# A change to a kernel

A Trainium2 kernel in raw Bass. Each change is traced through the code before it is run; then its result is given, and at the end why.

## The inputs

From the reference program:

~~~python
D_MODEL = 1024
BATCH = 1
SEQ = 256
DEPTH = 2
MEM_LEN = 256
D_FF = 2816
LN_EPS = 1e-5
RMS_EPS = 1e-6
ROPE_THETA = 10000.0
DEEPNORM_ALPHA = (2 * DEPTH) ** 0.25
DEEPNORM_BETA = (8 * DEPTH) ** -0.25
Q_BLOCK = 128
NEG_INF = -1e30
N_BRANCHES = 4
GMLP_CHUNK = 128
GMLP_GROUPS = 4
GMLP_WIDTH = 512
GMLP_GROUP_DIM = GMLP_WIDTH // GMLP_GROUPS
CONV_WIDTH = 512
CONV_K = 3
MLA_HEADS = 8
MLA_Q_RANK = 256
MLA_KV_RANK = 128
MLA_NOPE = 64
MLA_ROPE = 32
MLA_V = 64
NSA_HEADS = 8
NSA_KV_GROUPS = 2
NSA_HPG = NSA_HEADS // NSA_KV_GROUPS
NSA_DIM = 64
NSA_KV_WIDTH = NSA_KV_GROUPS * NSA_DIM
CMP_BLOCK = 32
CMP_STRIDE = 16
SLC_BLOCK = 64
SLC_TOPK = 8
WINDOW = 512
XATTN_HEADS = 4
XATTN_DIM = 128
IN_SPLITS = (GMLP_WIDTH, GMLP_WIDTH,
             CONV_WIDTH, CONV_WIDTH, CONV_WIDTH,
             MLA_Q_RANK, MLA_KV_RANK, MLA_ROPE,
             NSA_HEADS * NSA_DIM) + (NSA_KV_WIDTH,) * 6 + (NSA_HEADS * 3,) + (D_MODEL,) * N_BRANCHES
IN_WIDTH = sum(IN_SPLITS)
def setup_inputs(seed=0):
    out = dict(first_inputs(seed))
    for name, value in second_inputs(seed + 1).items():
        if name != "x":
            out[name + "_2"] = value
    return out
def setup_inputs(seed=0):
    import zlib
    import numpy as np
    out = dict(_drawn_inputs(seed))
    spreads = {}
    factors = {'b_in': 5.232,
     'gmlp_ln_g': 8.0,
     'gmlp_ln_b': 8.0,
     'gmlp_bs': 8.0,
     'mla_qnorm_g': 8.0,
     'mla_kvnorm_g': 8.0,
     'nsa_pe_k': 25.384,
     'nsa_pe_v': 8.0,
     'ple_norm_2': 14.339,
     'gla_gate_bias_2': 3.507,
     'gla_head_norm_2': 3.908,
     'lru_conv_b_2': 3.083,
     'lru_ba_2': 64.0,
     'lru_bx_2': 42.167,
     'hgrn_lb_logits_2': 8.0,
     'hgrn_head_norm_2': 2.842}
    for name, (base, spread) in spreads.items():
        noise = np.random.default_rng([zlib.crc32(name.encode()), seed]).standard_normal(out[name].shape)
        drawn = base * np.exp(spread * noise) if base else spread * noise
        out[name] = __import__('jax').numpy.asarray(drawn.astype(out[name].dtype))
    for name, factor in factors.items():
        out[name] = (out[name] * factor).astype(out[name].dtype)
    return out
~~~

## The kernel

This version passes the check below. Parts that the changes do not touch are left out, as marked.

~~~python
from contextlib import ExitStack
import numpy as np
import concourse.bass as bass
from concourse import mybir
P = 128
F32 = mybir.dt.float32
F32R = mybir.dt.float32r
BF16 = mybir.dt.bfloat16
ACT = mybir.ActivationFunctionType
ALU = mybir.AluOpType
AX = mybir.AxisListType
D = 1024
T = 256
DC = D // P
# ... lines 15 to 23 left out
Z_CC, Z_CH, Z_CB, Z_U, Z_N = 18, 22, 26, 30, 34
# ... lines 25 to 36 left out
def aside_number(stage, name):
    if stage == "gla":
        return DEPTH * len(ASIDE) + ASIDE_GLA.index(name)
    if stage == "hgrn":
        return DEPTH * len(ASIDE) + len(ASIDE_GLA) + ASIDE_HGRN.index(name)
    return stage * len(ASIDE) + ASIDE.index(name)
# ... lines 43 to 49 stand in the diff
             + 4 + 4 + 4 + 4)
    second = 2 * ffn + DC + 2
    mix0 = 17 + 4 + 1 + DC
    mix1 = 8 + 8 + 8 + 8 + DC
    return DEPTH * first + DEPTH * second + mix0 + mix1
# ... lines 55 to 117 left out
    after = (p[None] > p[:, None]) * NEG
# ... lines 119 to 141 left out
def build_program(nc, stream, small, table, masks, mix_w, mix_b, wcmp, x_in, mem_in, p_in, out):
# ... lines 143 to 146 left out
    with ctx:
        def sb(name, shape, dt=F32):
            return ctx.enter_context(nc.sbuf_tensor(name, shape, dt))
        def sem(name):
            return ctx.enter_context(nc.semaphore(name))
# ... lines 152 to 155 left out
        XH = sb("XH", [P, DC, T], F32R)
        XL = sb("XL", [P, DC, T], F32R)
        W8 = sb("W8", [P, DC, T])
        M = sb("M", [P, DC, T])
        Z = sb("Z", [P, Z_N, T])
        G = sb("G", [P, 2, DC, T])
        BH = sb("BH", [P, DC, T], F32R)
        BL = sb("BL", [P, DC, T], F32R)
        O = sb("O", [P, 4, T])
# ... lines 165 to 171 left out
        IDB = sb("IDB", [P, P], BF16)
        ZB = sb("ZB", [P, 512], BF16)
        WS = sb("WS", [P, 4, P])
        S1 = sb("S1", [P, T])
# ... lines 176 to 182 stand in the diff
        nm = sb("nm", [P, 2, 2])
        ls = sb("ls", [P, 2, 2])
        rl = sb("rl", [P, 2, 2])
        KC = sb("KC", [P, 2, CMP])
# ... lines 187 to 190 left out
        LC = sb("LC", [P, 5, 4])
        Y = ctx.enter_context(nc.psum_tensor("Y", [P, 4, 512], F32))
        R = ctx.enter_context(nc.psum_tensor("R", [P, RING, 512], F32))
        raw_landed = [sem(f"raw_landed{i}") for i in range(RAW)]
        hi_done, lo_done, block_begun = sem("hi_done"), sem("lo_done"), sem("block_begun")
        chunk_ready = sem("chunk_ready")
        bank_taken = [sem(f"bank_taken{i}") for i in range(RING)]
        small_landed, x_landed, wcmp_landed = sem("small_landed"), [sem("x_landed0"), sem("x_landed1")], sem("wcmp_landed")
        lb_shifted, lb_exp, stored_ready = sem("lb_shifted"), sem("lb_exp"), sem("stored_ready")
        mix_landed, in_landed = sem("mix_landed"), sem("in_landed")
        p_split = sem("p_split")
# ... lines 202 to 208 stand in the diff
        outs_scaled, outs_hi, outs_split = sem("outs_scaled"), sem("outs_hi"), sem("outs_split")
        act_step, dve_step = sem("act_step"), sem("dve_step")
        dve_act, dve_pe, act_dve, act_pe = sem("dve_act"), sem("dve_pe"), sem("act_dve"), sem("act_pe")
        scores_ready, pt_ready, o_ready, o_taken, y_ready = (sem("scores_ready"), sem("pt_ready"), sem("o_ready"),
                                                             sem("o_taken"), sem("y_ready"))
        out_stored, pool_const = sem("out_stored"), sem("pool_const")
        aside_ready, aside_taken = sem("aside_ready"), [sem(f"aside_taken{i}") for i in range(4)]
        lat_sq, lat_rstd, lat_scaled, lat_hi, lat_split = (sem("lat_sq"), sem("lat_rstd"), sem("lat_scaled"), sem("lat_hi"),
                                                           sem("lat_split"))
        v_centred, v_sq, v_rstd, v_normed = (sem("v_centred"), sem("v_sq"), sem("v_rstd"), sem("v_normed"))
        cx_built, kc_copied, vc_copied, kc_roped, q_roped = (sem("cx_built"), sem("kc_copied"), sem("vc_copied"),
                                                             sem("kc_roped"), sem("q_roped"))
        place_built, q_up, kv_up, ws_masked = sem("place_built"), sem("q_up"), sem("kv_up"), sem("ws_masked")
        cs_shifted, cs_exp, cmp_done = sem("cs_shifted"), sem("cs_exp"), sem("cmp_done")
        conv_split, us_split = sem("conv_split"), sem("us_split")
        def col(name, i=0, k=1):
            a = cols[name][0]
            return SM[:, a + i:a + i + k]
# ... lines 227 to 241 left out
        flat = lambda v: v.rearrange("p a t -> p (a t)")
        ROOTS_G = [(S2, S3), (flat(G[:, 0, 0:2, :]), flat(G[:, 0, 2:4, :]))]
# ... lines 244 to 259 left out
        def _(sp):
# ... lines 261 to 275 left out
                sp.dma_start(raw[:, n % RAW, :], stream[n]).then_inc(raw_landed[n % RAW], 16)
        @block.gpsimd
        def _(pool):
            pool.memset(ZB[:, :], 0.0).then_inc(pool_const, 1)
# ... lines 280 to 285 stand in the diff
                pool.tensor_tensor(wl[:, s, 512:], raw[:, r, 512:], wh[:, s, 512:].bitcast(F32), ALU.subtract).then_inc(lo_done, 1)
            trips = NB // BODY
            with pool.Fori(0, trips) as it:
# ... lines 289 to 295 left out
        def _(pe):
            t = Tally()
            t.n.update(block=0, chunk=0)
            def claim():
                m = t.n["chunk"]
                t.up("chunk")
                b = m % RING
                if m >= RING:
                    pe.wait_ge(bank_taken[b], t.value(("round", b)))
                t.up(("round", b))
                return R[:, b, :]
            def weights():
                n = t.n["block"]
                pe.wait_ge(lo_done, t.up("block"))
                return n % SPLIT
            def three(o, w, hi, lo, start, stop, begins=False, end=None):
                i = pe.matmul(o, wh[w], hi, start=start, stop=False, skip_group_check=True)
                if begins:
                    i.then_inc(block_begun, 1)
                pe.matmul(o, wh[w], lo, start=False, stop=False, skip_group_check=True)
                i = pe.matmul(o, wl[w], hi, start=False, stop=stop, skip_group_check=True)
                if end is not None:
                    i.then_inc(end, 1)
            def dense(hi, lo, k_tiles=DC, ready=None):
                s = weights()
                for j in range(8 // k_tiles):
                    o = claim()
                    for k in range(k_tiles):
                        if ready is not None and j == 0:
                            ready(k)
                        a = (j * k_tiles + k) * P
                        three(o[:, 0:T], (slice(None), s, slice(a, a + P)), hi[:, k, :], lo[:, k, :], k == 0,
                              k == k_tiles - 1, begins=j == 0 and k == 0, end=chunk_ready if k == k_tiles - 1 else None)
            def together(n, hi, lo, ready):
# ... lines 330 to 333 left out
                for k in range(DC):
                    ready(k)
                    for j, (s, o) in enumerate(zip(slots, outs)):
# ... lines 337 to 344 left out
                        if k == DC - 1:
                            i.then_inc(chunk_ready, 1)
            def tokens_major(hi, lo, per=2, tiles=DC, between=None):
                o = [claim(), claim()]
                for b in range(tiles // per):
                    s = weights()
                    for kk in range(per):
                        k = b * per + kk
                        for tt in range(TT):
# ... lines 354 to 361 left out
                            if last:
                                i.then_inc(chunk_ready, 1)
# ... lines 364 to 373 left out
            def spare_of(stage, name):
                n = aside_number(stage, name)
                if n >= 4:
                    pe.wait_ge(aside_taken[n % 4], n // 4)
                return Y[:, n % 4, :]
            def copied_of(stage, name):
                n = aside_number(stage, name)
                pe.wait_ge(aside_taken[n % 4], n // 4 + 1)
            def need(s, k=1):
                pe.wait_ge(s, t.up(s, k))
# ... lines 384 to 386 left out
            def ffn(ready):
# ... lines 388 to 392 left out
                def down(f, end=None):
                    from_dve()
                    s = weights()
                    for c in range(DC):
                        three(Y[:, c // 2, (c % 2) * T:(c % 2) * T + T], (slice(None), s, slice(c * P, c * P + P)),
                              HH[:, f % 2, :], HL[:, f % 2, :], False, False, begins=c == 0,
                              end=end if c % 2 == 1 else None)
# ... lines 400 to 409 left out
            def stats(n, wait):
                o = claim()
                for c in range(n[0]):
                    wait(c)
                    i = pe.matmul(o[:, 0:T], ONES, n[1](c), start=c == 0, stop=c == n[0] - 1, skip_group_check=True)
                i.then_inc(chunk_ready, 1)
            def norm(n, src, mean, wait=None, centring=None, scaling=None):
                if mean:
                    stats((n, src), wait)
# ... lines 419 to 513 left out
            def mixer(l):
                base = t.n["chunk"]
                def evicted(c):
                    m = z_chunk(base, c)
                    pe.wait_ge(bank_taken[m % RING], m // RING + 1)
# ... lines 519 to 551 left out
                def up():
# ... lines 553 to 556 left out
                    for j in range(4):
                        three(claim()[:, 0:T], (slice(None), s, slice(j * P, j * P + P)), BH[:, 2, :], BL[:, 2, :], True, True,
                              begins=j == 0, end=chunk_ready)
                    for tt in range(TT):
# ... lines 561 to 564 left out
                        pe.matmul(o, h, wl[sl], start=False, stop=True).then_inc(chunk_ready, 1)
# ... lines 566 to 641 left out
                for b in range(4):
                    pe.wait_ge(aside_taken[b], ((l + 1) * len(ASIDE) - b + 3) // 4)
# ... lines 644 to 672 left out
            def gla():
# ... lines 674 to 676 left out
                def evicted(m):
                    pe.wait_ge(bank_taken[(base + m) % RING], (base + m) // RING + 1)
                together(3, XH, XL, split_ready)
                for _ in range(3):
                    dense(XH, XL)
                evicted(c["lr"])
                gu, o = cols["gate_up"][0], spare("gate")
                for j in range(2):
# ... lines 685 to 691 stand in the diff
                        o = spare("kt")
                        for j in range(2):
                            for tt in range(TT):
                                a = (tt * 2 + j) * P
# ... lines 696 to 708 stand in the diff
                kv = [spare("kv0"), spare("kv1")]
                for m in range(2):
                    for h in range(4):
                        for r in range(2):
                            a, d, w = slice(64 * r, 64 * r + 64), slice(64 * (h % 2), 64 * (h % 2) + 64), m * T + (h // 2) * P
                            i = pe.matmul(kv[r][d, w:w + P], KT[a, m, h * 64:h * 64 + 64], V[a, m, h * P:h * P + P], start=True,
                                          stop=True, skip_group_check=True)
                            if m == 1 and h == 3:
# ... lines 717 to 723 stand in the diff
                for j in range(2):
                    for n in range(4):
                        for r in range(2):
                            d, w = slice(64 * r, 64 * r + 64), j * T + n * 64
# ... lines 728 to 731 left out
                dense(XH, XL)
                dense(XH, XL)
                for j in range(2):
# ... lines 735 to 742 stand in the diff
                    dense(BH, BL)
                return first
            def hgrn():
                base = t.n["chunk"]
                spare = lambda name: spare_of("hgrn", name)
                def evicted(m):
                    pe.wait_ge(bank_taken[(base + m) % RING], (base + m) // RING + 1)
                KT = G[:, 0, :, :].rearrange("p (j a) t -> p j (a t)", j=4)
# ... lines 751 to 820 left out
                evicted(9)
                evicted(11)
                outer(0)
                for c in range(16):
                    dense(XH, XL)
                    aside(c)
                first = t.n["chunk"]
                together(3, BH, BL, piece_ready)
# ... lines 829 to 835 stand in the diff
            from_act()
            for l in range(DEPTH):
                norm(DC, xs, True, lambda c: from_dve())
                first = mixer(l)
                from_dve()
                dense(BH, BL)
                def mem_keys():
                    dense(BH, BL)
# ... lines 844 to 872 left out
        def _(act):
            t = Tally()
            t.n.update(hi=0, chunk=0, begun=1)
            def split_next():
                n = t.n["hi"]
                if t.it is None and n >= NB:
                    return
                act.wait_ge(raw_landed[n % RAW], t.up(("raw", n % RAW), 16))
                if n >= SPLIT:
                    act.wait_ge(block_begun, t.up("begun"))
                t.up("hi")
                act.activation(wh[:, n % SPLIT, :], raw[:, n % RAW, :], ACT.Copy).then_inc(hi_done, 1)
            def step(i):
                i.then_inc(act_step, 1)
                act.wait_ge(act_step, t.up(act_step))
# ... lines 888 to 895 left out
            def chunk():
                m = t.n["chunk"]
                act.wait_ge(chunk_ready, t.up("chunk"))
                t.up(("round", m % RING))
                return m, R[:, m % RING, :]
# ... lines 901 to 905 left out
            def take(i, m, wait=True):
                i.then_inc(bank_taken[m % RING], 1)
                if wait:
                    act.wait_ge(bank_taken[m % RING], t.value(("round", m % RING)))
            def ready_of(stage, name):
                n = aside_number(stage, name)
                act.wait_ge(aside_ready, n + 1)
                return Y[:, n % 4, :]
            def took_of(i, stage, name):
                i.then_inc(aside_taken[aside_number(stage, name) % 4], 1)
            def need(s, k=1):
                act.wait_ge(s, t.up(s, k))
            def roots(stage, j, buffers):
                o = ready_of(stage, f"ss{j}")
                v, y = buffers[j % 2]
                step(act.activation(v[:, 0:512], o, ACT.Ln, scale=1.0 / 128 if stage == "gla" else 1.0 / 512, bias=EPS[:, 1:2]))
                act.activation(y[:, 0:512], v[:, 0:512], ACT.Exp, scale=-0.5).then_inc(o_rstd, 1)
# ... lines 923 to 968 left out
            def softmax(u, a):
# ... lines 970 to 972 left out
                for tt in range(TT):
                    i = act.activation(PR[:, b, cuts[tt]:cuts[tt + 1]], S[:, cuts[tt]:cuts[tt + 1]], ACT.Exp, scale=a["scale"],
                                       bias=nm[:, b, tt:tt + 1], accum_out=ls[:, b, tt:tt + 1])
# ... lines 976 to 998 left out
            def plain(dst, scale=1.0, wait=False):
                m, o = chunk()
                take(act.activation(dst, o[:, 0:T], ACT.Copy, scale=scale), m, wait)
            def mixer(l):
                def z(c):
                    split_next()
                    m, o = chunk()
                    take(act.activation(Z[:, c, :], o[:, 0:T], ACT.Identity, bias=col(f"b_in{l}", c)), m, wait=False)
                base = t.n["chunk"]
                def evicted(c):
                    m = z_chunk(base, c)
                    act.wait_ge(bank_taken[m % RING], m // RING + 1)
                ready = lambda name: ready_of(l, name)
                took = lambda i, name: took_of(i, l, name)
                def root(name, at, scale, eps, sem_):
                    o = ready(name)
                    step(act.activation(S2[:, at:at + T], o[:, 0:T], ACT.Ln, scale=scale, bias=EPS[:, eps:eps + 1]))
                    act.activation(S3[:, at:at + T], S2[:, at:at + T], ACT.Exp, scale=-0.5).then_inc(sem_, 1)
                def up():
# ... lines 1018 to 1020 left out
                    for j in range(4):
                        m, o = chunk()
                        act.activation(KM[0:64, 2 * j, :], o[0:64, 0:T], ACT.Copy)
                        take(act.activation(KM[64:128, 2 * j + 1, :], o[64:128, 0:T], ACT.Copy), m, wait=False)
                    for tt in range(TT):
                        m, o = chunk()
                        take(act.activation(VM[:, tt, :], o, ACT.Copy), m, wait=False)
                    o = ready("place")
                    act.activation(KM[64:128, 0:8:2, :], o[64:128, 0:T].unsqueeze(1).to_broadcast([64, 4, T]),
                                   ACT.Copy).then_inc(kv_up, 1)
                    took(act.activation(KM[0:64, 1:8:2, :], o[0:64, 0:T].unsqueeze(1).to_broadcast([64, 4, T]), ACT.Copy), "place")
                def aside(c):
# ... lines 1033 to 1040 left out
                    if c == 7:
                        for j in range(3):
                            act.wait_ge(lat_scaled, 3 * l + j + 1)
                            act.activation(BH[:, j, :], W8[:, j, :], ACT.Copy).then_inc(lat_hi, 1)
# ... lines 1045 to 1065 left out
                    if c == 27:
                        for tt in range(TT):
                            act.wait_ge(cs_shifted, 2 * l + tt + 1)
                            v = PR[:, 0, tt * P:tt * P + P]
                            act.activation(v, v, ACT.Exp, scale=0.125).then_inc(cs_exp, 1)
# ... lines 1071 to 1077 left out
                def gate(b, c):
                    split_next()
                    m, o = chunk()
                    j = b * DC + c
                    take(act.activation(G[:, b % 2, c, :], o[:, 0:T], ACT.Tanh, scale=0.5, bias=NB_IN[:, j:j + 1]), m, wait=False)
# ... lines 1083 to 1094 left out
                act.dma_start(G[:, 0, :, :], mem_in).then_inc(in_landed, 16)
# ... lines 1096 to 1113 left out
            def cross():
                for tt in range(TT):
                    m, o = chunk()
                    take(act.activation(Z[:, 8 + 2 * tt:10 + 2 * tt, :].rearrange("p a t -> p (a t)"), o, ACT.Copy), m, wait=False)
# ... lines 1118 to 1122 left out
                act.sem_inc(act_pe, 1)
# ... lines 1124 to 1128 left out
            def piece_hi(j, src):
                need(outs_scaled)
                act.activation(flat(BH[:, 2 * j:2 * j + 2, :]), src, ACT.Copy).then_inc(outs_hi, 1)
            def gla():
                c = mixer0_chunks()
                base = t.n["chunk"]
# ... lines 1135 to 1208 stand in the diff
                skip(DC)
            def hgrn():
                base = t.n["chunk"]
                def evicted(m):
                    act.wait_ge(bank_taken[(base + m) % RING], (base + m) // RING + 1)
                def silu_part(c):
                    split_next()
# ... lines 1216 to 1218 left out
                    act.activation(W8[:, c % 8, :], o[:, 0:T], ACT.Tanh, scale=0.5).then_inc(tanh_done, 1)
                def logs(b):
                    need(f_bounded)
                    v = W8[:, 4 * b:4 * b + 4, :]
                    act.activation(v, v, ACT.Ln).then_inc(f_logged, 1)
                def decays(b):
# ... lines 1225 to 1228 left out
                    act.activation(v, v, ACT.Exp).then_inc(cum_exp, 1)
# ... lines 1230 to 1232 left out
                def values(b):
                    for tt in range(TT):
                        m, o = chunk()
                        v = G[:, 1, :, :].rearrange("p (t b c) k -> p t b (c k)", t=2, b=2)[:, tt, b, :]
                        take(act.activation(v, o, ACT.Copy), m, wait=False)
                def outputs(j):
                    o = ready_of("hgrn", f"o{j}")
                    act.activation(PR[:, j % 2, :], o, ACT.Square).then_inc(o_squared, 1)
# ... lines 1241 to 1267 left out
                act.activation(LB[:, 0:2, :], LB[:, 0:2, :], ACT.Exp).then_inc(lb_exp, 1)
                for c in range(8):
                    split_next()
                    m, o = chunk()
                    take(act.activation(Z[:, 8 + c, :], o[:, 0:T], ACT.Tanh, scale=0.5), m, wait=False)
# ... lines 1273 to 1298 left out
            def constants():
                act.wait_ge(small_landed, 48)
                act.activation(CAUS[:, :], flat(Z[:, 0:2, :])[:, 0:3 * P], ACT.Copy)
                act.activation(IDB[:, :], IDF, ACT.Copy)
                give_pe(act.activation(CMSK[:, :, :].rearrange("p a b -> p (a b)"), Z[:, 1, P:T], ACT.Copy))
            split_next()
            for c in range(DC):
                act.wait_ge(x_landed[c // 4], 16)
                give_dve(act.activation(XH[:, c, :], X[:, c, :], ACT.Copy))
# ... lines 1308 to 1314 stand in the diff
            for l in range(DEPTH):
                ln = lambda i: norm(DC, xs, True, 1.0 / D, 0, lambda c: col(f"ln{i}_b{l}", c), XH)
                norm(DC, xs, True, 1.0 / D, 0, lambda c: col(f"ln1_b{l}", c), XH, keep=True)
# ... lines 1318 to 1334 left out
            for l in range(DEPTH):
# ... lines 1336 to 1342 left out
                act.dma_start(G[:, 0, 0:2, :], p_in[l]).then_inc(in_landed, 16)
# ... lines 1344 to 1355 left out
                for c in range(DC):
# ... lines 1357 to 1359 left out
                    act.sem_inc(act_dve, 1)
# ... lines 1361 to 1367 left out
        def _(dve):
            t = Tally()
            t.n.update(chunk=0)
            def step(i):
                i.then_inc(dve_step, 1)
                dve.wait_ge(dve_step, t.up(dve_step))
# ... lines 1374 to 1381 left out
            def chunk():
                m = t.n["chunk"]
                dve.wait_ge(chunk_ready, t.up("chunk"))
                t.up(("round", m % RING))
                return m, R[:, m % RING, :]
# ... lines 1387 to 1391 left out
            def take(i, m):
                i.then_inc(bank_taken[m % RING], 1)
                dve.wait_ge(bank_taken[m % RING], t.value(("round", m % RING)))
# ... lines 1395 to 1397 left out
            tt_, ts_, stt = dve.tensor_tensor, dve.tensor_scalar, dve.scalar_tensor_tensor
# ... lines 1399 to 1418 left out
            def ready_of(stage, name):
                n = aside_number(stage, name)
                dve.wait_ge(aside_ready, n + 1)
                return Y[:, n % 4, :]
            def took_of(i, stage, name):
                n = aside_number(stage, name)
                i.then_inc(aside_taken[n % 4], 1)
                dve.wait_ge(aside_taken[n % 4], n // 4 + 1)
            def need(s, k=1):
                dve.wait_ge(s, t.up(s, k))
            def give(i, s):
                i.then_inc(s, 1)
                dve.wait_ge(s, t.up(s))
            def roots(stage, j, buffers, o2, gain):
                need(o_rstd)
                o = ready_of(stage, f"ss{j}")
                v, y = (b[:, 0:512] for b in buffers[j % 2])
                w = S4[:, 0:512]
                took_of(ts_(v, o, 1.0 / 128 if stage == "gla" else 1.0 / 512, RMS_EPS, ALU.mult, ALU.add), stage, f"ss{j}")
                step(tt_(w, y, y, ALU.mult))
                step(stt(w, w, -0.5, v, ALU.mult, ALU.mult))
                step(stt(y, w, 1.5, y, ALU.add, ALU.mult))
                step(stt(o2, o2, gain, y, ALU.mult, ALU.mult))
            def piece_low(j, src):
                need(outs_hi)
                give(tt_(flat(BL[:, 2 * j:2 * j + 2, :]), src, flat(BH[:, 2 * j:2 * j + 2, :]).bitcast(F32), ALU.subtract),
                     outs_split)
# ... lines 1446 to 1452 left out
            def add_chunks(alpha, signal_act=False):
                for c in range(DC):
                    m, o = chunk()
                    take(stt(X[:, c, :], X[:, c, :], alpha, o[:, 0:T], ALU.mult, ALU.add), m)
                    if signal_act:
                        dve.sem_inc(dve_act, 1)
# ... lines 1459 to 1467 left out
            def norm(n, src, mean, scale, eps, gain, bias, hi, lo, between=0, behind=0):
                if mean:
                    m, o = chunk()
                    for c in range(n):
# ... lines 1472 to 1474 left out
                        else:
                            take(i, m)
                            dve.sem_inc(dve_act, 1)
# ... lines 1478 to 1519 left out
            def attention(units, filler):
                for u in range(len(units) + 2):
# ... lines 1522 to 1526 left out
                    if u >= 2 and units[u - 2]["last"]:
                        dve.wait_ge(o_ready, t.up(o_ready))
                        dve.tensor_copy(O[:, units[u - 2]["c"], :], Y[:, 3, 0:T]).then_inc(o_taken, 1)
                        dve.wait_ge(o_taken, t.up(o_taken))
            def attention_pairs(units, filler):
                for p in range(len(units) // 2 + 1):
# ... lines 1533 to 1539 left out
                    if p > 0 and units[2 * p - 1]["last"]:
                        dve.wait_ge(o_ready, t.up(o_ready))
                        dve.tensor_copy(O[:, units[2 * p - 1]["c"], :], Y[:, 3, 0:T]).then_inc(o_taken, 1)
# ... lines 1543 to 1549 left out
            def mixer(l):
                base = t.n["chunk"]
                def evicted(c):
                    m = z_chunk(base, c)
                    dve.wait_ge(bank_taken[m % RING], m // RING + 1)
                ready = lambda name: ready_of(l, name)
                took = lambda i, name: took_of(i, l, name)
# ... lines 1557 to 1591 left out
                dve.sem_inc(aside_taken[aside_number(l, "v_mean") % 4], 1)
# ... lines 1593 to 1609 left out
                dve.sem_inc(kc_copied, 1)
# ... lines 1611 to 1614 left out
                dve.sem_inc(vc_copied, 1)
# ... lines 1616 to 1619 left out
                dve.wait_ge(aside_taken[n % 4], n // 4 + 1)
# ... lines 1621 to 1637 left out
                dve.sem_inc(q_up, 1)
                skip(UP_CHUNKS - 8 + Z_N - Z_UP - 1)
                heads = lambda tt: PR[:, 0, tt * P:tt * P + P].rearrange("p (h n) -> p h n", n=CMP)
                for tt in range(TT):
# ... lines 1642 to 1648 left out
                    dve.sem_inc(cs_shifted, 1)
# ... lines 1650 to 1658 left out
                dve.sem_inc(cmp_done, 1)
# ... lines 1660 to 1697 left out
                dve.sem_inc(dve_act, 1)
# ... lines 1699 to 1702 left out
                dve.sem_inc(dve_pe, 1)
# ... lines 1704 to 1720 left out
            def gla():
                c = mixer0_chunks()
                base = t.n["chunk"]
                def evicted(m):
                    dve.wait_ge(bank_taken[(base + m) % RING], (base + m) // RING + 1)
                ready = lambda name: ready_of("gla", name)
                took = lambda i, name: took_of(i, "gla", name)
                lam, half_a, half_x, lam_e, gain = (LC[:, r, :] for r in range(5))
                give(stt(lam_e, col("lam", 0, 4), -1.0, col("lam", 0, 4), ALU.mult, ALU.max), lam_abs)
                ts_(lam, col("lam", 0, 4), 0.0, None, ALU.min)
                ts_(half_a, col("lru_ba", 0, 4), 0.5, None, ALU.mult)
                ts_(half_x, col("lru_bx", 0, 4), 0.5, None, ALU.mult)
                step(ts_(gain[:, 0:1], col("gla_hn"), 0.5, None, ALU.mult))
# ... lines 1734 to 1753 stand in the diff
                    step(dve.tensor_tensor_scan(e[:, j, :], tab("reset"), x[:, j, :], 0.0, ALU.mult, ALU.add))
# ... lines 1755 to 1770 stand in the diff
                    u = o[:, (n // 2) * T:(n // 2) * T + T].rearrange("p (c v) -> p c v", c=2)
                    if n == 0:
                        step(dve.tensor_copy(ST[:, 0, :, :], u))
                        continue
                    for j in range(2):
# ... lines 1776 to 1797 stand in the diff
                    m, o = chunk()
                    take(stt(Z[:, c["g"] + j, :], M[:, 4 + j, :], 1.0, o[:, 0:T], ALU.add, ALU.mult), m)
                def heads(j):
                    o2 = flat(O[:, 2 * j:2 * j + 2, :])
                    give(tt_(o2, o2, flat(Z[:, c["g"] + 2 * j:c["g"] + 2 * j + 2, :]), ALU.mult), outs_scaled)
                def scanned(j):
# ... lines 1804 to 1822 stand in the diff
                base = t.n["chunk"]
                def evicted(m):
                    dve.wait_ge(bank_taken[(base + m) % RING], (base + m) // RING + 1)
                gain, total = LC[:, 4, 1:2], c8[:, 0:4, :].rearrange("p a b -> p (a b)")
                ts_(gain, col("hg_hn"), 0.25, None, ALU.mult)
                l0, l1 = col("lb0", 0, DC), col("lb1", 0, DC)
# ... lines 1829 to 1860 left out
                def states(j):
# ... lines 1862 to 1875 left out
                    dve.sem_inc(states_done, 1)
# ... lines 1877 to 1984 left out
def chunk_blocks(w):
    k, n = w.shape
    t = w.reshape(k // P, P, n // P, P).transpose(2, 0, 1, 3).reshape(-1, 8, P, P)
    return t.transpose(0, 2, 1, 3).reshape(-1, P, 1024)
def token_blocks(w):
    return w.reshape(4, 2, P, 512).transpose(0, 2, 1, 3).reshape(4, P, 1024)
# ... lines 1991 to 1998 left out
def pack_stream(a):
    parts = []
    for l in range(DEPTH):
# ... lines 2002 to 2013 left out
        gates = w[:, Z_N * P:]
# ... lines 2015 to 2022 left out
    for l in range(DEPTH):
        for i in range(2):
            parts.append(ffn_blocks(a["ffn_w1_2"][l, i], a["ffn_w3_2"][l, i], a["ffn_w2_2"][l, i]))
            if i:
                parts += [chunk_blocks(a["ple_proj_2"][l]), chunk_blocks(a["ple_gate_2"][l])]
            elif l == 0:
                w = a["m0_w_in_2"][0]
# ... lines 2030 to 2043 stand in the diff
                parts += [chunk_blocks(w[:, D:2 * D]), token_blocks(w[:, 2 * D:2 * D + 512]), token_blocks(w[:, 2 * D + 512:3 * D]),
                          chunk_blocks(w[:, :D]), chunk_blocks(w[:, 3 * D:]), chunk_blocks(a["m1_w_out_2"][0])]
    return np.concatenate(parts)
# ... lines 2047 to 2102 left out
~~~

## The check

Each version is built for the chip and then run in the instruction-level simulator with its race detector on. The run must end, and the outputs must be finite and agree with the reference within bounds. A version can fail by a data race, a semaphore race, a deadlock, NaN or inf, wrong values, a read of memory that it has not written, or a refusal by the build. The simulator fills memory that was never written with NaN and refuses most reads of bytes that still belong to an earlier tile. The race detector takes semaphore waits and drains, with what follows from them, as order. Queue order serves between TensorE's matmuls and transposes, except in the row-tile case below; on another engine it does not order a compute instruction's write after an earlier compute instruction's read, whatever the distance. It also counts as data races, when nothing orders them, two engines on one PSUM bank and 32-partition quadrant, reads included; two matmuls from different row tiles of one tiling mode into one bank and quadrant; and two Pool instructions in which different Q7 cores both read or both write the same 16 partitions, the cores being counted from each operand's start partition. A wait on an engine's compute instruction covers its earlier compute instructions. Most reads of SBUF or PSUM bytes last written under another tensor's name are refused, padding included.

## Change 1, to the kernel above

~~~diff
--- before.py
+++ after.py
@@ -43,7 +43,7 @@
 def z_chunk(base, c):
     return base + c + (UP_CHUNKS if c > Z_UP else 0)
 def mixer0_chunks():
-    return dict(xr=0, lr=4, k=5, q=7, xg=9, g=13)
+    return dict(xr=0, lr=4, k=5, xg=7, q=11, g=13)
 def count_blocks():
     ffn = 3 * FC
     first = (2 * ffn + Z_N + 3 + Z_GATES + 4 * 4 + DC
@@ -176,7 +176,7 @@
         S2 = sb("S2", [P, 512])
         S3 = sb("S3", [P, 512])
         S4 = sb("S4", [P, 512])
-        EPS = sb("EPS", [P, 3])
+        EPS = sb("EPS", [P, 4])
         NB_IN = sb("NB_IN", [P, Z_GATES])
         GT = sb("GT", [P, 2, 24])
         mx = sb("mx", [P, 2, 2])
@@ -202,7 +202,7 @@
         lam_abs, gate_abs, gate_ln, cum_ready, cum_exp, k_decayed = (sem("lam_abs"), sem("gate_abs"), sem("gate_ln"),
                                                                      sem("cum_ready"), sem("cum_exp"), sem("k_decayed"))
         lconv_done, lconv_hi, lconv_split = sem("lconv_done"), sem("lconv_hi"), sem("lconv_split")
-        lru_arg, lru_a, lru_var, lru_sqrt = sem("lru_arg"), sem("lru_a"), sem("lru_var"), sem("lru_sqrt")
+        lam_ready, lru_a, lru_var, lru_sqrt = sem("lam_ready"), sem("lru_a"), sem("lru_var"), sem("lru_sqrt")
         gelu_arg, gelu_tanh, tanh_done = sem("gelu_arg"), sem("gelu_tanh"), sem("tanh_done")
         f_bounded, f_logged, states_done = sem("f_bounded"), sem("f_logged"), sem("states_done")
         o_squared, o_rstd = sem("o_squared"), sem("o_rstd")
@@ -280,6 +280,7 @@
             pool.memset(EPS[:, 0:1], LN_EPS).then_inc(pool_const, 1)
             pool.memset(EPS[:, 1:2], RMS_EPS).then_inc(pool_const, 1)
             pool.memset(EPS[:, 2:3], 1.0).then_inc(pool_const, 1)
+            pool.memset(EPS[:, 3:4], 1e-19).then_inc(pool_const, 1)
             def low(j):
                 r, s = j % RAW, j % SPLIT
                 pool.tensor_tensor(wl[:, s, 0:512], raw[:, r, 0:512], wh[:, s, 0:512].bitcast(F32), ALU.subtract)
@@ -685,7 +686,13 @@
                     i = pe.matmul(o[:, j * T:j * T + T], SM[0:16, gu + j * P:gu + j * P + P], Z[0:16, c["lr"], :], start=True,
                                   stop=True, skip_group_check=True)
                 i.then_inc(aside_ready, 1)
-                dense(XH, XL)
+                for _ in range(5):
+                    dense(XH, XL)
+                need(lconv_split)
+                s = weights()
+                for j in range(8):
+                    three(claim()[:, 0:T], (slice(None), s, slice(j * P, j * P + P)), BH[:, j % 4, :], BL[:, j % 4, :], True, True,
+                          begins=j == 0, end=chunk_ready)
                 def transposed_keys(b):
                     if b == 2:
                         need(k_decayed)
@@ -696,13 +703,8 @@
                                 i = pe.transpose(o[:, a:a + P], Z[:, c["k"] + j, tt * P:tt * P + P], IDF)
                         i.then_inc(aside_ready, 1)
                 tokens_major(XH, XL, between=transposed_keys)
-                need(lconv_split)
-                s = weights()
-                for j in range(8):
-                    three(claim()[:, 0:T], (slice(None), s, slice(j * P, j * P + P)), BH[:, j % 4, :], BL[:, j % 4, :], True, True,
-                          begins=j == 0, end=chunk_ready)
                 dense(XH, XL)
-                evicted(8)
+                evicted(20)
                 copied_of("gla", "kt")
                 KT = PR[:, 0, :].rearrange("p (t c) -> p t c", t=2)
                 V = Z[:, 26:30, :].rearrange("p (a b) t -> p a (b t)", a=2)
@@ -717,7 +719,7 @@
                                 i.then_inc(aside_ready, 1)
                 dense(XH, XL)
                 dense(XH, XL)
-                evicted(18)
+                evicted(22)
                 need(states_done)
                 ST = Z[:, 30:34, :].rearrange("p n (c v) -> p n c v", c=2)
                 o = [spare("o0"), spare("o1")]
@@ -735,8 +737,7 @@
                     o = spare(f"ss{j}")
                     need(o_squared)
                     pe.matmul(o, ONES, flat(M[:, 2 * j:2 * j + 2, :]), start=True, stop=True).then_inc(aside_ready, 1)
-                for _ in range(5):
-                    dense(XH, XL)
+                dense(XH, XL)
                 first = t.n["chunk"]
                 together(3, BH, BL, piece_ready)
                 for _ in range(DC - 3):
@@ -829,7 +830,7 @@
                 for _ in range(DC - 3):
                     dense(BH, BL)
                 return first
-            pe.wait_ge(pool_const, 4)
+            pe.wait_ge(pool_const, 5)
             xs = lambda c: X[:, c, :]
             ffn(split_ready)
             pe.wait_ge(small_landed, 48)
@@ -1135,74 +1136,86 @@
                 def column(z, scale=1.0):
                     split_next()
                     plain(Z[:, z, :], scale)
+                def twice(z, second, func, **how):
+                    split_next()
+                    m, o = chunk()
+                    act.activation(Z[:, z, :], o[:, 0:T], ACT.Copy)
+                    take(act.activation(second, o[:, 0:T], func, **how), m, wait=False)
                 for j in range(4):
-                    column(c["xr"] + j)
+                    twice(c["xr"] + j, Z[:, 22 + j, :], ACT.Identity, scale=col("lconv", 12 + j), bias=col("lconv_b", j))
                 column(c["lr"])
                 column(c["k"])
-                need(lconv_done)
-                act.activation(BH[:, 0:4, :], Z[:, 22:26, :], ACT.Copy).then_inc(lconv_hi, 1)
+                split_next()
+                o = ready_of("gla", "gate")
+                act.activation(Z[:, 18, :], o[:, 0:T], ACT.Identity, bias=col("gate_b", 0))
+                took_of(act.activation(Z[:, 19, :], o[:, T:2 * T], ACT.Identity, bias=col("gate_b", 1)), "gla", "gate")
+                plain(Z[:, c["k"] + 1, :])
                 act.preload_act_table_set("natural_log_exp_and_others")
-                column(c["k"] + 1)
+                for j in range(2):
+                    twice(c["xg"] + j, G[:, 1, 4 + j, :], ACT.Square)
                 need(lam_abs)
                 step(act.activation(LC[:, 3, :], LC[:, 3, :], ACT.Exp, scale=-1.0))
                 act.activation(LC[:, 3, :], LC[:, 3, :], ACT.Ln, bias=EPS[:, 2:3]).then_inc(gate_ln, 1)
+                need(lconv_done)
+                act.activation(BH[:, 0:4, :], Z[:, 22:26, :], ACT.Copy).then_inc(lconv_hi, 1)
                 need(gate_abs)
                 e = Z[:, 20:22, :]
                 step(act.activation(e, e, ACT.Exp, scale=-1.0))
                 act.activation(e, e, ACT.Ln, bias=EPS[:, 2:3]).then_inc(gate_ln, 1)
+                for j in range(2, 4):
+                    twice(c["xg"] + j, G[:, 1, 4 + j, :], ACT.Square)
+                act.preload_act_table_set("exp_and_others")
                 split_next()
+                for j in range(8):
+                    m, o = chunk()
+                    take(act.activation(W8[:, j, :], o[:, 0:T], ACT.Tanh, scale=0.5, bias=LC[:, 1 + j // 4, j % 4:j % 4 + 1]), m,
+                         wait=j == 7)
                 split_next()
                 need(cum_ready)
                 act.activation(e, e, ACT.Exp)
                 act.activation(c8[:, 0, :], c8[:, 0, :], ACT.Exp).then_inc(cum_exp, 1)
                 split_next()
+                need(lam_ready)
+                w, a, g = W8[:, 0:4, :], G[:, 0, 4:8, :], G[:, 1, 4:8, :]
+                for j in range(4):
+                    i = act.activation(a[:, j, :], w[:, j, :], ACT.Exp, scale=LC[:, 0, j:j + 1], bias=LC[:, 0, j:j + 1])
+                step(i)
+                for j in range(4):
+                    act.activation(w[:, j, :], w[:, j, :], ACT.Tanh, scale=LC[:, 3, j:j + 1], bias=LC[:, 3, j:j + 1])
+                act.activation(G[:, 0, 0:4, :], a, ACT.Square).then_inc(lru_a, 1)
+                split_next()
+                need(gelu_arg)
+                act.activation(g, g, ACT.Tanh, scale=0.7978845608028654 * 0.044715).then_inc(gelu_tanh, 1)
                 split_next()
                 o = ready_of("gla", "kt")
                 took_of(act.activation(PR[:, 0, :], o, ACT.Copy), "gla", "kt")
                 for tt in range(TT):
                     m, o = chunk()
                     take(act.activation(flat(Z[:, 26 + 2 * tt:28 + 2 * tt, :]), o, ACT.Copy), m, wait=False)
-                act.preload_act_table_set("exp_and_others")
+                act.preload_act_table_set("natural_log_exp_and_others")
+                column(c["q"], 0.125)
+                need(lru_var)
+                step(act.activation(w, w, ACT.Ln, bias=EPS[:, 3:4]))
+                act.activation(w, w, ACT.Exp, scale=0.5).then_inc(lru_sqrt, 1)
+                column(c["q"] + 1, 0.125)
                 split_next()
-                for j in range(8):
-                    m, o = chunk()
-                    take(act.activation(W8[:, j, :], o[:, 0:T], ACT.Tanh, scale=0.5, bias=LC[:, 1 + j // 4, j % 4:j % 4 + 1]), m,
-                         wait=False)
-                column(c["q"], 0.125)
-                need(lru_arg)
-                w = W8[:, 0:4, :]
-                step(act.activation(G[:, 0, 4:8, :], w, ACT.Exp))
-                act.activation(w, w, ACT.Tanh).then_inc(lru_a, 1)
-                column(c["q"] + 1, 0.125)
-                column(c["xg"])
-                act.preload_act_table_set("natural_log_exp_and_others")
-                need(lru_var)
-                step(act.activation(w, w, ACT.Ln))
-                act.activation(w, w, ACT.Exp, scale=0.5).then_inc(lru_sqrt, 1)
-                column(c["xg"] + 1)
                 for j in range(2):
                     o = ready_of("gla", f"o{j}")
                     act.activation(flat(M[:, 2 * j:2 * j + 2, :]), o, ACT.Square).then_inc(o_squared, 1)
                     took_of(act.activation(flat(O[:, 2 * j:2 * j + 2, :]), o, ACT.Copy), "gla", f"o{j}")
-                column(c["xg"] + 2)
-                column(c["xg"] + 3)
+                split_next()
+                split_next()
                 for j in range(2):
                     roots("gla", j, ROOTS_G)
                 act.preload_act_table_set("exp_and_others")
-                def gate(j):
-                    split_next()
+                split_next()
+                for j in range(4):
                     m, o = chunk()
                     act.activation(M[:, 4 + j, :], o[:, 0:T], ACT.Tanh, scale=0.5).then_inc(tanh_done, 1)
-                gate(0)
-                need(gelu_arg)
-                g = G[:, 1, 4:8, :]
-                act.activation(g, g, ACT.Tanh, scale=0.7978845608028654).then_inc(gelu_tanh, 1)
-                for j in range(1, 4):
-                    gate(j)
-                piece_hi(0, flat(O[:, 0:2, :]))
+                piece_hi(0, flat(Z[:, 18:20, :]))
+                piece_hi(1, flat(Z[:, 20:22, :]))
                 split_next()
-                piece_hi(1, flat(Z[:, 18:20, :]))
-                piece_hi(2, flat(Z[:, 20:22, :]))
+                piece_hi(2, flat(O[:, 0:2, :]))
                 piece_hi(3, flat(O[:, 2:4, :]))
                 for _ in range(DC - 1):
                     split_next()
@@ -1308,7 +1321,7 @@
                 if c == 3:
                     split_next()
             split_next()
-            act.wait_ge(pool_const, 4)
+            act.wait_ge(pool_const, 5)
             xs = lambda c: X[:, c, :]
             ffn(constants)
             t.up(y_ready, 4)
@@ -1734,20 +1747,20 @@
                 for j in range(4):
                     evicted(c["xr"] + j)
                     x, y = Z[:, c["xr"] + j, :], Z[:, 22 + j, :]
-                    step(ts_(y, x, col("lconv", 12 + j), col("lconv_b", j), ALU.mult, ALU.add))
                     for d in range(1, 4):
                         i = stt(y[:, d:T], x[:, 0:T - d], col("lconv", 4 * (3 - d) + j), y[:, d:T], ALU.mult, ALU.add)
                         give(i, lconv_done) if j == 3 and d == 3 else step(i)
-                o, x, e = ready("gate"), Z[:, 18:20, :], Z[:, 20:22, :]
-                step(ts_(x[:, 0, :], o[:, 0:T], col("gate_b", 0), None, ALU.add))
-                took(ts_(x[:, 1, :], o[:, T:2 * T], col("gate_b", 1), None, ALU.add), "gate")
+                x, e = Z[:, 18:20, :], Z[:, 20:22, :]
+                n = aside_number("gla", "gate")
+                dve.wait_ge(aside_taken[n % 4], n // 4 + 1)
                 give(stt(e, x, -1.0, x, ALU.mult, ALU.max), gate_abs)
                 step(ts_(x, x, 0.0, 1.0 / 16.0, ALU.min, ALU.mult))
                 need(lconv_hi)
                 give(tt_(BL[:, 0:4, :], Z[:, 22:26, :], BH[:, 0:4, :].bitcast(F32), ALU.subtract), lconv_split)
                 need(gate_ln)
                 step(tt_(lam, lam, lam_e, ALU.subtract))
-                step(ts_(lam, lam, 4.0, None, ALU.mult))
+                step(ts_(lam_e, lam, -4.0, None, ALU.mult))
+                give(ts_(lam, lam, 4.0, None, ALU.mult), lam_ready)
                 need(gate_ln)
                 step(stt(x, e, -1.0 / 16.0, x, ALU.mult, ALU.add))
                 for j in range(2):
@@ -1755,16 +1768,19 @@
                 cum = e.rearrange("p c (n s) -> p (c n) s", s=64)
                 step(dve.tensor_copy(c8[:, 0, :], cum[:, :, 63]))
                 give(tt_(cum, c8[:, 0, :].unsqueeze(2).to_broadcast([P, 8, 64]), cum, ALU.subtract), cum_ready)
+                evicted(c["xg"] + 3)
+                xg, g = Z[:, c["xg"]:c["xg"] + 4, :], G[:, 1, 4:8, :]
+                give(stt(g, g, 1.0 / 0.044715, xg, ALU.add, ALU.mult), gelu_arg)
                 need(cum_exp)
-                evicted(c["k"] + 1)
                 k = Z[:, c["k"]:c["k"] + 2, :]
                 give(tt_(k, k, e, ALU.mult), k_decayed)
-                evicted(16)
+                evicted(18)
                 w, v, xr, a = W8[:, 0:4, :], W8[:, 4:8, :], Z[:, 22:26, :], G[:, 0, 4:8, :]
-                for j in range(4):
-                    i = ts_(w[:, j, :], w[:, j, :], 1.0, lam[:, j:j + 1], ALU.add, ALU.mult)
-                give(i, lru_arg)
                 step(stt(xr, v, 1.0, xr, ALU.add, ALU.mult))
+                need(lru_a)
+                give(stt(w, G[:, 0, 0:4, :], 1.0, w, ALU.add, ALU.mult), lru_var)
+                need(gelu_tanh)
+                step(stt(g, g, 1.0, xg, ALU.add, ALU.mult))
                 ST = Z[:, 30:34, :].rearrange("p n (c v) -> p n c v", c=2)
                 for n in range(4):
                     o = ready(f"kv{n % 2}")
@@ -1776,22 +1792,11 @@
                         i = stt(ST[:, n, j, :], ST[:, n - 1, j, :], c8[:, 0, 4 * j + n:4 * j + n + 1], u[:, j, :], ALU.mult, ALU.add)
                         took(i, f"kv{n % 2}") if n > 1 and j == 1 else step(i)
                 dve.sem_inc(states_done, 1)
-                need(lru_a)
-                step(tt_(v, a, a, ALU.mult))
-                step(stt(w, v, 1.0, w, ALU.add, ALU.mult))
-                give(ts_(w, w, -1.0, 1e-19, ALU.mult, ALU.max), lru_var)
                 need(lru_sqrt)
                 step(stt(xr, xr, 0.5, w, ALU.mult, ALU.mult))
                 for j in range(4):
                     i = dve.tensor_tensor_scan(G[:, 1, j, :], a[:, j, :], xr[:, j, :], 0.0, ALU.mult, ALU.add)
                 step(i)
-                for j in range(2):
-                    roots("gla", j, ROOTS_G, flat(O[:, 2 * j:2 * j + 2, :]), gain[:, 0:1])
-                evicted(c["xg"] + 3 + 10)
-                xg, g = Z[:, c["xg"]:c["xg"] + 4, :], G[:, 1, 4:8, :]
-                step(tt_(g, xg, xg, ALU.mult))
-                step(ts_(g, g, 0.044715, 1.0, ALU.mult, ALU.add))
-                give(tt_(g, g, xg, ALU.mult), gelu_arg)
                 skip(c["g"] + 10)
                 def gate(j):
                     need(tanh_done)
@@ -1804,19 +1809,21 @@
                     v = slice(2 * j, 2 * j + 2)
                     give(stt(flat(Z[:, 18 + 2 * j:20 + 2 * j, :]), flat(G[:, 1, v, :]), 0.5, flat(g[:, v, :]), ALU.mult, ALU.mult),
                          outs_scaled)
+                def normed(j):
+                    roots("gla", j, ROOTS_G, flat(O[:, 2 * j:2 * j + 2, :]), gain[:, 0:1])
+                scanned(0)
+                scanned(1)
+                normed(0)
                 gate(0)
                 gate(1)
+                gate(2)
+                piece_low(0, flat(Z[:, 18:20, :]))
+                piece_low(1, flat(Z[:, 20:22, :]))
                 heads(0)
-                need(gelu_tanh)
-                step(stt(g, g, 1.0, xg, ALU.add, ALU.mult))
-                scanned(0)
-                gate(2)
-                scanned(1)
                 gate(3)
+                normed(1)
                 heads(1)
-                piece_low(0, flat(O[:, 0:2, :]))
-                piece_low(1, flat(Z[:, 18:20, :]))
-                piece_low(2, flat(Z[:, 20:22, :]))
+                piece_low(2, flat(O[:, 0:2, :]))
                 piece_low(3, flat(O[:, 2:4, :]))
                 add_chunks(1.0, signal_act=True)
             def hgrn():
@@ -2030,14 +2037,14 @@
                 part = lambda s, n, w=w: w[:, s:s + n]
                 lr = columns_of(w, np.r_[1536:1552, [-1] * 112])
                 gates = [part(1024 + P * h, P) for h in (0, 2, 1, 3)]
-                fm = chunk_blocks(np.concatenate([part(1552, 512), lr, part(256, 256), part(0, 256), part(2064, 512)] + gates, 1))
+                fm = chunk_blocks(np.concatenate([part(1552, 512), lr, part(256, 256), part(2064, 512), part(0, 256)] + gates, 1))
                 tiles = np.zeros((8, P, P), w.dtype)
                 for n, name in enumerate(("lru_wa_2", "lru_wx_2")):
                     g = a[name][0]
                     tiles[4 * n:4 * n + 4, :64, :64] = g[0::2]
                     tiles[4 * n:4 * n + 4, 64:, 64:] = g[1::2]
-                wo = a["m0_w_out_2"][0].reshape(DC, P, D)[[0, 2, 4, 5, 6, 7, 1, 3]].reshape(D, D)
-                parts += [fm[:7], token_blocks(part(512, 512)), tiles.transpose(1, 0, 2).reshape(1, P, 1024), fm[7:],
+                wo = a["m0_w_out_2"][0].reshape(DC, P, D)[[4, 5, 6, 7, 0, 2, 1, 3]].reshape(D, D)
+                parts += [fm[:11], tiles.transpose(1, 0, 2).reshape(1, P, 1024), token_blocks(part(512, 512)), fm[11:],
                           chunk_blocks(wo)]
             else:
                 w = a["m1_w_in_2"][0]
~~~

### Trace

1. Hunks in order.
- `mixer0_chunks`: xg moves to 7, q to 11.
- EPS gains column 3, with a fifth `pool_const` increment; two waits go from 4 to 5.
- `lru_arg` becomes `lam_ready`.
- PE: five dense blocks and the gate tiles now precede `tokens_major`; `evicted(20)` and `evicted(22)`; one final dense.
- ACT: `twice` writes Z[22:26] and G[:,1,4:8]; the gate bias, LRU and gelu work is moved.
- DVE: the convolution start, gate bias, clamp and squares are removed; gelu comes early; the output pieces are reordered.
- Host: fm order, tile position and wo rows.

2. Do stream and chunk numbers agree? `fm[:11]` is xr 4, lr 1, k 2, xg 4. PE runs `together(3)`, three dense, then five dense: 11. The tiles are block 11, the tokens 12..15. Then come one, two, the two unchanged, and one dense: 6, for q 2 and g 4. With wo's 8 the total is 30. Chunks are xr 0-3, lr 4, k 5-6, xg 7-10, tiles 11-18, values 19-20, q 21-22, g 23-26. `evicted(18)`, `(20)`, `(22)` hit the last tile, value and q chunk. `skip(c["g"] + 10)` is 23, so DVE starts at g's first chunk.

3. ACT's splits: xr, lr and k0 give 6; the gate one 7; xg 9 and 11; before the tile loop 12; before `cum_ready` 13; before `lam_ready` 14; before `gelu_arg` 15; before kt 16; q 17 and 18; one 19; two 21; before the g loop 22; after piece 1, 23; seven more, 30. The count equals the blocks.

4. Can a split wait on a block that PE cannot begin? RING and SPLIT are assigned in left-out lines; Y holds four banks, so a ring of four is the most PSUM has room for, and it is taken here. Assume split s (from 0) needs local block s begun. Split 6 needs PE past `evicted(c["lr"])`, and lr was evicted at the fifth column. Split 11 needs the tile block, so `lconv_split`: DVE gives it after `lconv_hi`, which ACT issues before `gate_abs` and before that split. `lconv_done` needs only xr. Split 15 needs token block 3, behind `need(k_decayed)`; DVE gives that after `cum_exp`, already incremented by ACT. Split 18 begins chunk 23, whose bank held 19, taken in the value loop. Splits 19 and 20 begin chunks 24 and 25, with 20 and 21 taken. Split 21 begins chunk 26 after both ss matmuls; those need only `o_squared` and the kv banks that DVE freed.

5. The tail: split 21 precedes the g loop. `together(3)` claims chunks 27-29, whose banks held 23-25. DVE runs `gate(0)`, `gate(1)`, `gate(2)` before `piece_low(0)`, so these are taken. Its first piece needs `outs_split`, and that needs `piece_hi(0)`, issued before split 22. `scanned(0)` and `scanned(1)` give the first two `outs_scaled`; `heads(0)` the third, `heads(1)` the fourth, before `piece_low(2)`. Split 25 needs all four pieces, and `piece_hi(3)` stands ahead of it. No cycle appears.

6. DVE's gate input: ACT writes Z 18 and 19 from the gate bank; the second write increments `aside_taken`. DVE waits for `n // 4 + 1`, which covers both writes. Could another increment meet this wait? The next user of that slot is o0 if the left-out name list runs gate, kt, kv0, kv1, o0; o0 waits on `states_done`, later on DVE. The ACT increment stands alone there.

7. Convolution: the Identity write to Z[22+j] carries `bank_taken`, and `evicted(c["xr"] + j)` waits for it; the preceding Copy is earlier on ACT. Scale and bias as [P,1] operands are what ACTIVATE takes per the Trainium skill's ScalarE page. The removed multiply-add is thus reproduced.

8. Was the removed `evicted(c["k"] + 1)` needed? ACT's `plain` into k+1 precedes its `cum_exp` increment, and DVE waits on `cum_exp`. Covered.

9. Gelu: Square lands in G[:,1,4+j], the instruction carrying the take, so `evicted(c["xg"] + 3)` covers all four and the Z copies. The product (x²+1/0.044715)·x with scale 0.79788·0.044715 equals the old argument. `gelu_arg` and `gelu_tanh` order both in-place writes.

10. LRU on ACT: the tile loop waits at j==7, so w is complete. The four Exp end in `step(i)`, which also orders the in-place Tanh after their reads and Square after a is written. `lam_ready` comes after the stepped `lam_e` update, so both scales are final. half_a and half_x are written without their own signal, but ACT has since waited on `lconv_done`, from a later DVE instruction. No stale bias remains.

11. Signs: lam is a log-sigmoid times 4, negative; lam_e is its opposite. a = exp(lam·t+lam), w = tanh(lam_e·t+lam_e), and (a²+1)·w = 1−a². Can the argument dip below zero and make Ln NaN without the old max? For t at or above −1, rounding is monotone, so |lam_e·t| never exceeds lam_e and the sum is at least 0. At zero, EPS[:,3] gives Ln(1e-19), the old floor. The rounding lost near t=−1 in the argument is no more than the rounding of t itself, even with the large lru_ba.

12. EPS[:,3]: written by Pool's fifth counted memset (ZB, three old, one new); ACT waits for 5 first. A wait of 4 elsewhere could only be in left-out lines.

13. Reused buffers: Square into G[:,0,0:4] is read by DVE before `lru_var`; ACT's `roots` j=1 writes there after `need(lru_var)`. a in G[:,0,4:8] is untouched by roots. DVE's `(v+1)*xr` rewrites Z[22:26] after ACT's BH copy, ordered by `lconv_hi`. Writing Z[18:22] in `scanned` follows ACT's exponent through `cum_exp`. BH and BL are rewritten after the tile matmuls: ACT consumed chunk 18, and DVE passed `evicted(18)`.

14. `normed` reads O, copied by ACT before the roots' `o_rstd` increment, so the copy is covered. The g loop leaves each bank to DVE behind `tanh_done`; ACT then reads only other banks, so no bank meets two engines.

15. wo rows [4,5,6,7,0,2,1,3] match pieces Z18, Z20, O 0:2, O 2:4. q and xg weights match the new Z columns. Table sets: Ln work lies under the log set, Tanh under exp_and_others.

16. Nothing printed fails. The riskiest new access is Ln reading w without a clamp, closed by the nonnegative argument and `bias=EPS[:, 3:4]`; next is the moved tile block, closed by `need(lconv_split)` with `lconv_hi` issued before ACT's split 11. The remaining doubt is the left-out SPLIT lead and SBUF total, the latter growing only by a few bytes. The forecast is a pass.

Verdict before the run: it passes the check (chance of passing: 87 in 100).

### Result

The version passed the check. It also gave the right result on a Trainium2 chip.

## Why change 1 passed

A near version failed with a data race:

~~~text
RaceCondition: Single-core race (core 0)
READ(Z) without proper synchronization with prior op WRITE(Z) which is Activation instruction #1280, but this READ is only synchronized with Activation instructions through #1276.
Prior Instruction I-16979 : ACT Activation wait:S[aside_ready]>=61 out=[dt.float32@Z_set+4608:[[8704, 128], [1, 256]]] in=[dt.float32@Y_set:[[2048, 128], [1, 256]], dt.float32@SM_set+778:[[814, 128], [1, 1]], 1, 0] func=ActivationFunctionType.Identity 
[cut]
~~~

From that version to this one:

~~~diff
--- before.py
+++ after.py
@@ -203,6 +203,5 @@
                                                                      sem("cum_ready"), sem("cum_exp"), sem("k_decayed"))
         lconv_done, lconv_hi, lconv_split = sem("lconv_done"), sem("lconv_hi"), sem("lconv_split")
-        lam_ready, lru_a, lru_var, lru_sqrt, gate_x = (sem("lam_ready"), sem("lru_a"), sem("lru_var"), sem("lru_sqrt"),
-                                                       sem("gate_x"))
+        lam_ready, lru_a, lru_var, lru_sqrt = sem("lam_ready"), sem("lru_a"), sem("lru_var"), sem("lru_sqrt")
         gelu_arg, gelu_tanh, tanh_done = sem("gelu_arg"), sem("gelu_tanh"), sem("tanh_done")
         f_bounded, f_logged, states_done = sem("f_bounded"), sem("f_logged"), sem("states_done")
@@ -1152,5 +1151,4 @@
                 took_of(act.activation(Z[:, 19, :], o[:, T:2 * T], ACT.Identity, bias=col("gate_b", 1)), "gla", "gate")
                 plain(Z[:, c["k"] + 1, :])
-                act.sem_inc(gate_x, 1)
                 act.preload_act_table_set("natural_log_exp_and_others")
                 for j in range(2):
@@ -1754,5 +1752,6 @@
                         give(i, lconv_done) if j == 3 and d == 3 else step(i)
                 x, e = Z[:, 18:20, :], Z[:, 20:22, :]
-                need(gate_x)
+                n = aside_number("gla", "gate")
+                dve.wait_ge(aside_taken[n % 4], n // 4 + 1)
                 give(stt(e, x, -1.0, x, ALU.mult, ALU.max), gate_abs)
                 step(ts_(x, x, 0.0, 1.0 / 16.0, ALU.min, ALU.mult))
~~~

The bias additions moved from DVE to ACT, so DVE now reads `Z[:, 18:20, :]` written by another engine. Their order rests on `took_of(act.activation(Z[:, 19, :], ...), "gla", "gate")`, an increment carried by the second write itself, and on `dve.wait_ge(aside_taken[n % 4], n // 4 + 1)`. By the check's rule, a wait on an engine's compute instruction covers its earlier compute instructions, so the write of Z 18 is covered too.

The near version waited with `need(gate_x)`, fed by a bare `act.sem_inc(gate_x, 1)`, after a `plain` that does not wait. The message blames I-16979, Activation #1280, while the read is synchronized only through #1276. Its output offset 4608 is 18 × 256, which is Z 18. The reader is likely `stt(e, x, -1.0, x, ...)`; the cut message does not print it.

The deciding rule comes from the Trainium skill's PSUM page: a sequencer-only increment waits for earlier instructions to be dispatched, not completed. The message agrees. `aside_ready>=61` makes the gate number 60, so its slot is 0 and the DVE wait value is 16.

The removed clamp is sound too: (a² + 1)·tanh(−ln a) equals 1 − a², and `bias=EPS[:, 3:4]` keeps Ln off zero.

The trace in hindsight. The forecast was right. Step 6 decided it: it ties the DVE wait to the completion of "the second write" and covers both Z columns. Recounted: 11 + 1 + 4 + 6 + 8 = 30 blocks and as many splits; tiles are chunks 11-18, g 23-26. Step 16 ranked Ln as the riskiest access, while the near run shows the gate handoff to be a real one. Steps 4 and 5 rested on a ring of four and an unseen SPLIT; steps 4 and 6 also on the unprinted name list for the banks' reuse. The pass settles, for this build and these inputs, the doubts about deadlock, SBUF space and a NaN from Ln.

To carry over. When a computation moves to another engine, check that the increment its reader waits for is carried by the last writing instruction or a later compute instruction of that engine, or stands behind a wait or an explicit drain that covers the writes. A bare `sem_inc` after writes that nothing waited for or drained does not signal their completion.
